# A change to a kernel

A Trainium2 kernel in Tile for eight cores. Each change is traced through the code before it is run; then its result is given, and at the end why.

## The inputs

From the reference program:

~~~python
D_MODEL = 1024
BATCH = 1
SEQ = 1024
DEPTH = 2
DIFF_HEADS = 4
DIFF_QK_DIM = 32
DIFF_V_DIM = 2 * DIFF_QK_DIM
ATTN_BLOCK = 128
DIL_HEADS = 6
DIL_HEAD_DIM = 64
DIL_PATTERNS = ((128, 1), (512, 4), (2048, 16))
DIL_BLOCK = 128
SSD_HEADS = 6
SSD_HEAD_DIM = 64
SSD_GROUPS = 2
SSD_HEADS_PER_GROUP = SSD_HEADS // SSD_GROUPS
SSD_STATE = 128
SSD_CONV = 4
SSD_CHUNK = 128
SSD_INNER = SSD_HEADS * SSD_HEAD_DIM
SSD_XBC = SSD_INNER + 2 * SSD_GROUPS * SSD_STATE
DIFF_WIDTH = DIFF_HEADS * DIFF_V_DIM
DIL_WIDTH = DIL_HEADS * DIL_HEAD_DIM
MIX_WIDTH = DIFF_WIDTH + DIL_WIDTH + SSD_INNER
IN_SIZES = (DIFF_HEADS * 2 * DIFF_QK_DIM, DIFF_HEADS * 2 * DIFF_QK_DIM, DIFF_WIDTH,
            DIL_WIDTH, DIL_WIDTH, DIL_WIDTH,
            SSD_INNER, SSD_XBC, SSD_HEADS)
IN_WIDTH = sum(IN_SIZES)
IN_OFFSETS = tuple(sum(IN_SIZES[:i + 1]) for i in range(len(IN_SIZES) - 1))
D_FF = 2816
FFN_CONV = 3
ROPE_THETA = 10000.0
NORM_EPS = 1e-6
~~~

The reference program's inputs, by name, type and shape, before any split over the cores:

~~~text
x: bfloat16 [1, 1024, 1024]
pre_mix_norm: bfloat16 [2, 1024]
w_in: bfloat16 [2, 1024, 3206]
diff_lambda: bfloat16 [2, 4, 32]
diff_head_norm: bfloat16 [2, 64]
ssd_conv_w: bfloat16 [2, 4, 896]
ssd_conv_b: bfloat16 [2, 896]
ssd_dt_bias: bfloat16 [2, 6]
ssd_A_log: bfloat16 [2, 6]
ssd_D: bfloat16 [2, 6]
ssd_norm: bfloat16 [2, 384]
w_out: bfloat16 [2, 1024, 1024]
post_mix_norm: bfloat16 [2, 1024]
pre_ffn_norm: bfloat16 [2, 1024]
ffn_up: bfloat16 [2, 1024, 5632]
ffn_conv_w: bfloat16 [2, 3, 5632]
ffn_conv_b: bfloat16 [2, 5632]
ffn_down: bfloat16 [2, 2816, 1024]
post_ffn_norm: bfloat16 [2, 1024]
~~~

## The kernel

This version passes the check below. Parts that the changes do not touch are left out, as marked.

~~~python
import math
from contextlib import ExitStack
import numpy as np
import ml_dtypes
import concourse.bass as bass
from concourse import mybir
from concourse.libnrt import PhysicalAddress, get_dma_mask_from_physical, logical_to_physical_core_id
BF = mybir.dt.bfloat16
HF = mybir.dt.float16
F32 = mybir.dt.float32
A = mybir.AluOpType
F = mybir.ActivationFunctionType
# ... lines 13 to 16 left out
S = 1024
# ... lines 18 to 26 left out
def _tables():
    r = np.arange(128)
    pos = np.arange(S, dtype=np.float64)
    tabs = np.zeros((2, 128, 2, S))
# ... lines 31 to 50 left out
    j = np.arange(S)
    maskq = np.zeros((2, 128, S))
# ... lines 53 to 69 left out
def kernel(tc, ins, outs):
# ... lines 71 to 76 left out
    def dbg(name, ap):
        if DBG is not None:
            DBG(tc, name, ap)
    def after(inst, *prev, info=SYNC):
        for p_ in prev:
            tc.add_manual_dep(inst.ins, p_.ins.name, info, reason="order")
    class Tables:
        cur = None
        load = None
        used = []
    def table(name):
        i = nc.scalar.preload_act_table_set(name)
        after(i, *Tables.used, info=NOSYNC)
        if Tables.load is not None:
            after(i, Tables.load, info=NOSYNC)
        Tables.load, Tables.used = i, []
    def act(out, in_, func, **kw):
        i = nc.scalar.activation(out, in_, func, **kw)
        if func in (F.Exp, F.Ln, F.Silu):
            after(i, Tables.load, info=NOSYNC)
            Tables.used.append(i)
        return i
    EXPSET, SILUSET = "natural_log_exp_and_others", "silu_and_others"
    with ExitStack() as es:
        cp = es.enter_context(tc.tile_pool(name="cp", bufs=1))
        wp = es.enter_context(tc.tile_pool(name="wp", bufs=1))
        hpool = es.enter_context(tc.tile_pool(name="hp", bufs=1))
        sp = es.enter_context(tc.tile_pool(name="sp", bufs=2))
        psum = {}
        nphase = [0]
        def phase(nb):
# ... lines 108 to 112 left out
            psum["b"] = st.enter_context(tc.tile_pool(name=f"pb{i_}", bufs=nb, space=PSUM, reuse_waits="tile"))
            psum["s"] = st.enter_context(tc.tile_pool(name=f"ps{i_}", bufs=8 - 2 * nb, space=PSUM, reuse_waits="tile"))
        phase(2)
        def warm(n, width=128):
            pw = small([128, width])
            for _ in range(n):
                nc.tensor.matmul(pw[:], lhsT=ident, rhs=ident[:, 0:width], start=True, stop=True)
        def big(shape=(128, 1024), dt=F32):
            return psum["b"].tile(list(shape), dt, tag="big", name="big")
        def small(shape, dt=F32):
            return psum["s"].tile(list(shape), dt, tag="sm", name="sm")
        def lnexp(ss, n, cols, tag):
            ln = sp.tile([128, cols], F32, name=f"ln_{tag}")
            act(ln[:], ss, F.Ln, bias=eps[:], scale=1.0 / n)
            rs = sp.tile([128, cols], F32, name=f"rs_{tag}")
            act(rs[:], ln[:], F.Exp, scale=-0.5)
            return rs
        xin = cp.tile([128, D], BF, name="xin")
        nc.sync.dma_start(out=xin[:], in_=ins["x"][0])
        grow = cp.tile([128, 128], BF, name="grow")
        nc.vector.memset(grow[:], 0.0)
        table(EXPSET)
        eye = cp.tile([128, 128], HF, name="eye")
        nc.scalar.dma_start(out=eye[:], in_=T["eye"][:])
        ident = eye[:]
        sq = cp.tile([128, 2, 128], BF, name="sq")
        nc.scalar.dma_start(out=sq[:], in_=T["sq"][:])
        causT, identb = (sq[:, i, :] for i in range(2))
        crow = cp.tile([128, 128], BF, name="crow")
        nc.vector.memset(crow[:], 0.0)
# ... lines 143 to 148 stand in the diff
        nc.vector.memset(one[:], 1.0)
        gpt = small([128, 32], BF)
        nc.tensor.transpose(gpt[:], grow[0:32, :], identb[0:32, 0:32])
        gT = cp.tile([128, 32], F32, name="gT")
        nc.vector.tensor_copy(gT[:], gpt[:])
        W = [dict(), dict()]
        def load_qkv(l, which, *gate):
            if "qkv" not in W[l]:
                W[l]["qkv"] = wp.tile([128, 8, 3, 2, 64], BF, name="wqkv")
            w = W[l]["qkv"]
            src = ins["w_in"][l]
# ... lines 160 to 166 left out
        def load_ssd(l, *gate):
            w = wp.tile([128, 8, 1286], BF, name="wssd")
            for c0, c1 in ((384, 1286), (0, 384)):
                after(nc.sync.dma_start(out=w[:, :, c0:c1], in_=ins["w_in"][l][:, 1920 + c0:1920 + c1].rearrange("(k p) c -> p k c", p=128)), *gate)
            W[l]["ssd"] = w
        def load_out(l, *gate):
            w = wp.tile([128, 8, 1024], BF, name="wout")
            for h in range(2):
                after(nc.sync.dma_start(out=w[:, 4 * h:4 * h + 4, :], in_=ins["w_out"][l, 512 * h:512 * h + 512].rearrange("(k p) c -> p k c", p=128)), *gate)
            W[l]["out"] = w
        def load_up(l, *gate):
            w = wp.tile([128, 8, 2, FC], BF, name="wup")
            for gv in range(2):
                o = nc.sync.snap(pid * FC + gv * DFF)
                after(nc.sync.dma_start(out=w[:, :, gv, :], in_=ins["ffn_up"][l][:, bass.ds(o, FC)].rearrange("(k p) c -> p k c", p=128)), *gate)
            W[l]["up"] = w
        def load_down(l, fp, *gate):
            w = fp.tile([128, 8, 3, 1024], BF, name="wdown")
            for j in range(3):
                n = FT[j]
                after(nc.sync.dma_start(out=w[:n, :, j, :], in_=ins["ffn_down"][l].rearrange("(r c) d -> c r d", r=8)[j * 128:j * 128 + n]), *gate)
            W[l]["down"] = w
        load_qkv(0, (0, 1))
        x = cp.tile([128, D], F32, name="x")
        xb = cp.tile([128, D], BF, name="xin")
        def sumsq(src_halves, tag):
            ss = sp.tile([128, 2], F32, name=f"ss_{tag}")
            for h, s_ in enumerate(src_halves):
                jk = sp.tile([128, 512], BF, name="junk")
                nc.scalar.activation(jk[:], s_, F.Square, accum_out=ss[:, h:h + 1])
# ... lines 197 to 200 left out
        def make_h(ss, goff, xsrc):
            rs = lnexp(ss[:], D, 1, "h")
            xn = sp.tile([128, D], HF, name="xnorm", bufs=1)
            hts = []
            tiles = [hpool.tile([128, 8, 2, 128], HF, name=f"HT{i}") for i in range(4)]
            with tc.collective(replica_groups=GROUPS, shared_outs=[t[:] for t in tiles], sems=4) as cc:
                incs = []
                for h in range(2):
                    c = slice(512 * h, 512 * h + 512)
                    nc.vector.tensor_scalar(xn[:, c], xsrc[:, c], rs[:], None, op0=A.mult)
                    pt = small([128, 4, 128], HF)
                    for k in range(4):
                        nc.tensor.transpose(pt[:, k, :], xn[:, (4 * h + k) * 128:(4 * h + k + 1) * 128], ident)
                    ht = hpool.tile([128, 4, 128], HF, name=f"hT{h}")
                    last_h[0] = nc.vector.tensor_mul(ht[:], pt[:], gT[:, goff + 4 * h:goff + 4 * h + 4].unsqueeze(2).broadcast_to([128, 4, 128]))
                    hts.append(ht)
                    for i in (2 * h, 2 * h + 1):
                        incs.append(cc.remote_dma_broadcast_einops(
                            tiles[i][:].rearrange("p r k t -> p r (k t)"),
                            ht[:, 2 * (i % 2):2 * (i % 2) + 2, :].rearrange("p k t -> p (k t)"),
                            remote_sem=cc.sems[i], repeat="R p f -> S p R f"))
# ... lines 222 to 225 left out
        def allgather(pool, src, n, name, dt=BF):
            t = pool.tile([128, 8, n], dt, name=name)
            with tc.collective(replica_groups=GROUPS, shared_outs=[t[:]], sems=1) as cc:
                inc = cc.remote_dma_broadcast_einops(t[:], src, remote_sem=cc.sems[0], repeat="R p f -> S p R f")
# ... lines 230 to 232 left out
        def post_norm(pm, gain, last=False):
# ... lines 234 to 236 left out
            for h in range(2):
                jk = sp.tile([128, 512], BF, name="junk")
                nc.scalar.activation(jk[:], pm[h][:], F.Square, accum_out=ss[:, h:h + 1])
# ... lines 240 to 244 left out
            for h in range(2):
# ... lines 246 to 248 left out
                if not last:
                    jk = sp.tile([128, 512], BF, name="junk")
                    nc.scalar.activation(jk[:], x[:, c], F.Square, accum_out=ss[:, h:h + 1])
# ... lines 252 to 259 left out
        h0 = last_h[0]
        gate0 = [h0]
        def load(dst, src, *gate):
            after(nc.sync.dma_start(out=dst, in_=src), *(gate or gate0))
        qsc = cp.tile([128, 1], F32, name="qsc")
        load(qsc[:], T["qsc"][bass.ds(typ, 1)].rearrange("o p b -> (o p) b"))
        perm = cp.tile([128, 128], HF, name="perm")
        load(perm[:], T["perm"][bass.ds(typ, 1)].rearrange("o p b -> (o p) b"))
        load_qkv(0, (2,), h0)
        tabs = cp.tile([128, 2, S], HF, name="tabs")
        load(tabs[:], T["tabs"][bass.ds(typ, 1)].rearrange("o p a b -> (o p) a b"))
# ... lines 271 to 287 stand in the diff
            load(t[:], ap.partition_broadcast(128))
            return t
        P = [dict(), dict()]
        def load_params(l):
            p = P[l]
            p["dtb"] = bcast(f"dtb{l}", ins["ssd_dt_bias"][l], 6)
            p["al"] = bcast(f"alog{l}", ins["ssd_A_log"][l], 6)
            p["D"] = bcast(f"ssdD{l}", ins["ssd_D"][l], 6)
            p["ssdn"] = bcast(f"ssdn{l}", ins["ssd_norm"][l], 384)
            p["dh"] = bcast(f"dhn{l}", ins["diff_head_norm"][l], 64)
            p["lm"] = bcast(f"lam{l}", ins["diff_lambda"][l].rearrange("a b -> (a b)"), 128)
        def load_norms(l):
            p = P[l]
            p["pmn"] = bcast(f"pmn{l}", ins["post_mix_norm"][l], D)
            p["pfn"] = bcast(f"pfn{l}", ins["post_ffn_norm"][l], D)
            fr = p["fr"] = cp.tile([4, 2, FC], BF, name=f"frow{l}")
            for gv in range(2):
                o = nc.sync.snap(pid * FC + gv * DFF)
                load(fr[0:3, gv, :], ins["ffn_conv_w"][l][:, bass.ds(o, FC)])
                load(fr[3:4, gv, :], ins["ffn_conv_b"][l:l + 1, bass.ds(o, FC)])
        def derive_mix(l):
            p = P[l]
            li = 0.8 - 0.6 * math.exp(-0.3 * l)
            lp = cp.tile([128, 2, 32], F32, name=f"lp{l}")
            lv = p["lm"][:].rearrange("p (a b c) -> p a b c", a=2, b=2)
            nc.vector.tensor_mul(lp[:], lv[:, :, 0, :], lv[:, :, 1, :])
            ls = cp.tile([128, 2], F32, name=f"ls{l}")
            nc.vector.reduce_sum(ls[:], lp[:], axis=X)
            p["dhn"] = cp.tile([128, 64], F32, name=f"dhg{l}")
            nc.vector.tensor_scalar_mul(p["dhn"][:], p["dh"][:], 1.0 - li)
            ea = cp.tile([128, 6], F32, name=f"ea{l}")
            le = cp.tile([128, 2], F32, name=f"le{l}")
            p["A"] = cp.tile([128, 6], F32, name=f"A{l}")
            p["nlam"] = cp.tile([128, 1], F32, name=f"nlam{l}")
            def exps():
                act(ea[:], p["al"][:], F.Exp)
                act(le[:], ls[:], F.Exp)
# ... lines 325 to 330 left out
        def derive_ffn(l):
            p = P[l]
            fr = p["fr"]
            pt = small([128, 6, 4], BF)
            t = cp.tile([128, 6, 4], F32, name=f"fT{l}")
            for gv in range(2):
                for j in range(3):
                    n = FT[j]
                    nc.tensor.transpose(pt[:n, 3 * gv + j, :], fr[:, gv, 128 * j:128 * j + n], identb[0:4, 0:4])
# ... lines 340 to 343 left out
        diags = [None, None]
        def make_diags(l, *gate):
            dg = cp.tile([128, 4, 7, 128], HF, name="cdiag")
            for m in range(7):
                w4 = cT[:, 28 * l + m:28 * l + 28:7]
                i_ = nc.gpsimd.tensor_mul(dg[:, :, m, :], ident.unsqueeze(1).broadcast_to([128, 4, 128]), w4.unsqueeze(2).broadcast_to([128, 4, 128]))
                after(i_, *gate)
            diags[l] = dg
        make_diags(0)
        load_params(0)
        for l in range(2):
# ... lines 355 to 357 left out
            else:
                hts, HT, trig_h = make_h(ss, 8, x)
                warm(5)
# ... lines 361 to 363 left out
            mp = mxs.enter_context(tc.tile_pool(name=f"mx{l}", bufs=1, reuse_waits="tile"))
            order = tc.manual_schedule(engines={mybir.EngineType.PE, mybir.EngineType.Activation, mybir.EngineType.DVE})
            order.__enter__()
            wq, wssd = w["qkv"], w["ssd"]
            raw = [mp.tile([128, S], HF, name=f"PT{i}", bufs=2)[:] for i in range(2)]
            qk = [mp.tile([128, S], HF, name=f"qk{i}") for i in range(2)]
            QT, KT = qk
            pqk = []
            mneg = mp.tile([128, 8, 2], F32, name="mneg")
            den = mp.tile([128, 8, 2], F32, name="den")
            osrc = mp.tile([128, 8, 128], HF, name="osrc")
            V = mp.tile([128, 8, 128], HF, name="V")
# ... lines 376 to 383 stand in the diff
                cs = slice(512 * c, 512 * c + 512)
                nc.scalar.activation(raw[0][:, cs], pq[:, 0, :], F.Copy, scale=qsc[:])
                nc.scalar.activation(raw[1][:, cs], pq[:, 1, :], F.Copy)
            def rope(c):
                cs = slice(512 * c, 512 * c + 512)
                for i in range(2):
                    pw = small([128, 512])
                    nc.tensor.matmul(pw[:], lhsT=perm[:], rhs=raw[i][:, cs], start=True, stop=True)
                    t1 = mp.tile([128, 512], HF, name="ropet1", bufs=2)
                    nc.vector.tensor_mul(t1[:], raw[i][:, cs], tabs[:, 0, cs])
                    t2 = mp.tile([128, 512], HF, name="ropet2", bufs=2)
                    nc.vector.tensor_mul(t2[:], pw[:], tabs[:, 1, cs])
                    nc.vector.tensor_add(qk[i][:, cs], t1[:], t2[:])
            def proj_v(t0, t1, pv=None, c0=None):
                if pv is None:
                    pv, c0 = small([128, 4, 128]), t0
                for t in range(t0, t1):
                    for k in range(8):
                        nc.tensor.matmul(pv[:, t - c0, :], lhsT=HT[k // 2][:, t, k % 2, :], rhs=wq[:, k, 2].rearrange("p a b -> p (a b)"), start=(k == 0), stop=(k == 7))
                return pv, c0
            def evac_v(pv, c0):
                nc.scalar.activation(V[:, c0:c0 + 4, :], pv[:], F.Copy)
# ... lines 406 to 423 stand in the diff
                sc, pss = Sc[qb]
                nc.vector.tensor_tensor_reduce(out=sc[:, a, :n], in0=pss[a][:, :n], in1=maskq[:, (7 - qb) * 128:], scale=-1.0, scalar=-NEG, op0=A.add, op1=A.min, accum_out=mneg[:, qb, a:a + 1])
            def score(qb):
                score_mm(qb)
                score_max(qb, 0)
                score_max(qb, 1)
            def expo(qb, a=None):
                n = (qb + 1) * 128
                if a in (0, None):
                    Pq[qb] = mp.tile([128, 2, S], HF, name="pq", bufs=3)
                sc, pq = Sc[qb][0], Pq[qb]
                for a_ in ((0, 1) if a is None else (a,)):
                    act(pq[:, a_, :n], sc[:, a_, :n], F.Exp, scale=-1.0, bias=mneg[:, qb, a_:a_ + 1], accum_out=den[:, qb, a_:a_ + 1])
            def trans(qb):
                pq = Pq.pop(qb)
                nb = qb + 1
# ... lines 440 to 446 stand in the diff
                        PTs[qb].append(PT[:, a])
                    nc.scalar.activation(PT[:], pt[:], F.Copy)
                    return
                for a in range(2):
                    pt = small([128, nb, 128], HF)
                    PT = mp.tile([128, nb, 128], HF, name=f"PT{a}", bufs=2)
                    for kb in range(nb):
                        nc.tensor.transpose(pt[:, kb, :], pq[:, a, kb * 128:kb * 128 + 128], ident)
                    if a == 0:
                        nc.scalar.activation(PT[:], pt[:], F.Copy)
                    else:
                        nc.vector.tensor_copy(PT[:], pt[:])
                    PTs[qb].append(PT[:])
            def av(qb):
                PT = PTs.pop(qb)
                rd = sp.tile([128, 2, 1], F32, name="rden")
                nc.vector.reciprocal(rd[:], den[:, qb, :].unsqueeze(2))
                po = small([128, 2, 64])
                for a in range(2):
                    for kb in range(qb + 1):
                        nc.tensor.matmul(po[:, a, :], lhsT=PT[a][:, kb, :], rhs=V[:, kb, 64 * a:64 * a + 64], start=(kb == 0), stop=(kb == qb))
                nc.vector.tensor_mul(osrc[:, qb, :].rearrange("p (a d) -> p a d", a=2), po[:], rd[:].broadcast_to([128, 2, 64]))
            def mt(shape, dt_, name):
                return mp.tile(list(shape), dt_, name=name)
            xs = mt([128, 7, 132], HF, "xs")
            siz = mt([128, 384], HF, "siz")
            dtx = mt([128, 6], F32, "dtx")
            cvs = mt([128, 7, 128], HF, "cvs")
            xn = mt([128, 5, 128], HF, "xn")
            xh = xn[:, 0:3, :].rearrange("p a (b c) -> p (a b) c", b=2)
            dt, a_, nab, edt, ldt, tot_ = (mt([128, 6], F32, n_) for n_ in ("dt", "a_", "nab", "edt", "ldt", "tot"))
            ag = mt([128, 6, 128], HF, "ag")
            eac = mt([128, 12], F32, "eac")
# ... lines 480 to 486 stand in the diff
                for m0, m1 in ((0, 4), (4, 7)):
                    px = small([128, 4, 128])
                    for m in range(m0, m1):
                        for k in range(8):
                            nc.tensor.matmul(px[:, m - m0, :], lhsT=wssd[:, k, 384 + m * 128:384 + (m + 1) * 128], rhs=hts[k // 4][:, k % 4, :], start=(k == 0), stop=(k == 7))
                    nc.vector.tensor_copy(hs[:, m0:m1, :], px[:, 0:m1 - m0, 125:128])
                    nc.scalar.activation(xs[:, m0:m1, 3:131], px[:, 0:m1 - m0, :], F.Copy)
                    if m0 == 0 and mid is not None:
                        mid()
                R["halo"], R["trig"] = allgather(mp, hs[:].rearrange("p a b -> p (a b)"), 21, "halo", HF)
            def ssd_pz():
                pz = R["pz"] = small([128, 390])
                for k in range(8):
                    nc.tensor.matmul(pz[:, 0:384], lhsT=hts[k // 4][:, k % 4, :], rhs=wssd[:, k, 0:384], start=(k == 0), stop=(k == 7))
                for k in range(8):
                    nc.tensor.matmul(pz[:, 384:390], lhsT=hts[k // 4][:, k % 4, :], rhs=wssd[:, k, 1280:1286], start=(k == 0), stop=(k == 7))
                nc.vector.tensor_add(dtx[:], pz[:, 384:390], p["dtb"][:])
                nc.vector.scalar_tensor_tensor(nab[:], dtx[:], -1.0, dtx[:], op0=A.mult, op1=A.min)
            def ssd_siz():
                act(siz[:], R["pz"][:, 0:384], F.Silu)
            def ssd_halo():
                hpd = mt([128, 21, 8], F32, "hpd")
                nc.vector.tensor_mul(hpd[:], R["halo"][:].rearrange("p r f -> p f r"), sel[:, 72:80].unsqueeze(1).broadcast_to([128, 21, 8]))
                with nc.allow_low_precision("one nonzero term"):
                    nc.vector.reduce_sum(xs[:, :, 0:3], hpd[:].rearrange("p (a b) r -> p a b r", a=7), axis=X)
# ... lines 512 to 535 stand in the diff
                R["mix"][1]()
                nc.vector.scalar_tensor_tensor(dt[:], dtx[:], 0.0, ldt[:], op0=A.max, op1=A.add)
                nc.vector.tensor_mul(a_[:], dt[:], p["A"][:])
                nc.gpsimd.tensor_mul(ag[:], fsq[:, 1:2, :].broadcast_to([128, 6, 128]), a_[:].unsqueeze(2).broadcast_to([128, 6, 128]))
            def ssd_ptn():
                ptn = small([128, 5, 128], HF)
                for m in range(5):
                    nc.tensor.transpose(ptn[:, m, :], cvs[:, m, :], ident)
                nc.vector.tensor_copy(xn[:], ptn[:])
            def ssd_pc():
                pc = small([128, 18])
                for i in range(3):
                    nc.tensor.matmul(pc[:, 6 * i:6 * i + 6], lhsT=fsq[:, i, :], rhs=a_[:], start=True, stop=True)
                act(eac[:], pc[:, 0:12], F.Exp)
                R["pc"] = pc
            def ssd_xd():
                pc = R["pc"]
                nc.vector.tensor_copy(tot_[:], pc[:, 12:18])
                nc.vector.tensor_copy(st8[:, 384:390], tot_[:])
                nc.vector.tensor_sub(st8[:, 390:396], tot_[:], st8[:, 384:390])
                nc.vector.tensor_mul(xdt[:], xh, dt[:].unsqueeze(2).broadcast_to([128, 6, 64]))
                xdd = R["xdd"] = mt([128, 6, 64], BF, "xdd")
                nc.vector.tensor_mul(xdd[:], xdt[:], eac[:, 6:12].unsqueeze(2).broadcast_to([128, 6, 64]))
            def ssd_state():
                xdd = R["xdd"]
                pst = small([128, 2, 192])
                for g in range(2):
                    nc.tensor.matmul(pst[:, g, :], lhsT=xn[:, 3 + g, :], rhs=xdd[:, 3 * g:3 * g + 3, :].rearrange("p a b -> p (a b)"), start=True, stop=True)
                nc.scalar.activation(st8[:, 0:384], pst[:].rearrange("p a b -> p (a b)"), F.Copy)
                R["sta"], R["trig"] = allgather(mp, st8[:], 396, "sta")
            def ssd_cb():
                pcb = small([128, 2, 128])
                for g in range(2):
                    nc.tensor.matmul(pcb[:, g, :], lhsT=cvs[:, 3 + g, :], rhs=cvs[:, 5 + g, :], start=True, stop=True)
                cbm = R["cbm"] = mt([128, 2, 128], BF, "cbm")
                nc.vector.tensor_mul(cbm[:], pcb[:], causT.unsqueeze(1).broadcast_to([128, 2, 128]))
            def ssd_decay():
                pl = big((128, 8, 128))
                for h in range(6):
                    nc.tensor.matmul(pl[:, h, :], lhsT=ag[:, h, :], rhs=causT, start=True, stop=True)
# ... lines 576 to 581 stand in the diff
                nc.vector.tensor_add(yd[:], yd[:], pyd[:])
                ydf = yd[:].rearrange("p a b -> p (a b)")
                nc.gpsimd.tensor_mul(ydf, ydf, siz[:])
            def ssd_weights():
                sta = R["sta"]
                tt = mt([128, 8, 6], F32, "tt")
                nc.vector.tensor_add(tt[:], sta[:, :, 384:390], sta[:, :, 390:396])
                wt = mt([128, 8, 6, 8], F32, "y")
                nc.vector.tensor_mul(wt[:], tt[:].rearrange("p j h -> p h j").unsqueeze(1).broadcast_to([128, 8, 6, 8]), sel[:, 0:64].rearrange("p (c j) -> p c j", c=8).unsqueeze(2).broadcast_to([128, 8, 6, 8]))
                ws = mt([128, 8, 6], F32, "ws")
                nc.vector.reduce_sum(ws[:], wt[:], axis=X)
                nc.vector.tensor_add(ws[:], ws[:], sel[:, 64:72].unsqueeze(2).broadcast_to([128, 8, 6]))
                we = R["we"] = mt([128, 8, 6], F32, "we")
                act(we[:], ws[:], F.Exp)
            def ssd_we():
                sta, we = R["sta"], R["we"]
                pr = R["pr"] = sta[:, :, 0:384].rearrange("p c (a b) -> p c a b", a=6)
                for c in range(4):
                    nc.gpsimd.tensor_mul(pr[:, c], pr[:, c], we[:, c, :].unsqueeze(2).broadcast_to([128, 6, 64]))
            def ssd_prev():
                pr, we = R["pr"], R["we"]
# ... lines 603 to 611 stand in the diff
                for n_, c in enumerate((0, 1, 2, 4, 5, 3, 6, 7)):
                    nc.tensor.matmul(ppv[:], lhsT=identb, rhs=pr[:, c].rearrange("p a b -> p (a b)"), start=(n_ == 0), stop=(n_ == 7))
                prev = R["prev"] = mt([128, 384], BF, "prev")
                nc.scalar.activation(prev[:], ppv[:], F.Copy)
            def ssd_out2():
                prev = R["prev"]
                pyo = R["pyo"] = small([128, 6, 64])
                for g in range(2):
                    nc.tensor.matmul(pyo[:, 3 * g:3 * g + 3, :].rearrange("p a b -> p (a b)"), lhsT=cvs[:, 5 + g, :], rhs=prev[:, 192 * g:192 * g + 192], start=True, stop=True)
            def ssd_y():
                pyo = R["pyo"]
                y = mt([128, 6, 64], F32, "y")
                nc.vector.tensor_mul(y[:], pyo[:], esz[:])
                nc.vector.tensor_add(y[:], y[:], yd[:])
                yf = R["yf"] = y[:].rearrange("p a b -> p (a b)")
                ssg = mt([128, 2], F32, "ssg")
                for g in range(2):
                    jk = sp.tile([128, 512], BF, name="junk")
                    nc.scalar.activation(jk[:, :192], yf[:, 192 * g:192 * g + 192], F.Square, accum_out=ssg[:, g:g + 1])
                R["rsg"] = lnexp(ssg[:], 192, 2, "g")
            osd = mt([128, 384], HF, "osd")
# ... lines 633 to 638 left out
            od = mp.tile([128, 4, 64], F32, name="od")
            oq = mp.tile([128, 4, 64], F32, name="oq")
            sso = mp.tile([128, 4], F32, name="sso")
            odb = mp.tile([128, 4, 64], HF, name="odb")
            odf = odb[:].rearrange("p a b -> p (a b)")
            kidx = [5, 6, 7, 2, 3, 4, 0, 1]
            mT = [mp.tile([128, n_, 128], HF, name=f"mT{i_}") for i_, n_ in enumerate((3, 3, 2))]
            og = mp.tile([128, 8, 128], HF, name="og")
# ... lines 647 to 649 left out
            def tr(a0, a1, g):
                pt = small([128, 4, 128], HF)
                for i in range(a0, a1):
                    nc.tensor.transpose(pt[:, i - a0, :], srcs[i], ident)
                nc.vector.tensor_copy(mT[g][:], pt[:, 0:a1 - a0, :])
            def om(i, c):
                nc.tensor.matmul(pmx[c][:], lhsT=mT[i // 3][:, i % 3, :], rhs=w["out"][:, kidx[i], 512 * c:512 * c + 512], start=(i == omo[0]), stop=(i == omo[-1]), skip_group_check=True)
            def weights():
                gate0[0] = R["trig"]
                if l == 0:
                    load_norms(0)
                load_out(l, R["trig"])
                load_up(l, R["trig"])
                if l == 0:
                    load_params(1)
                    load_norms(1)
                    load_qkv(1, (0, 1, 2), R["trig"])
            def exchange():
                dbg(f"osrc{l}", osrc[:].rearrange("p a b -> p (a b)"))
                with tc.collective(replica_groups=GROUPS, shared_outs=[og[:]], sems=1) as cc:
                    inc = cc.remote_dma_broadcast_einops(og[:], osrc[:], remote_sem=cc.sems[0], rearrange="R P S F -> S P R F")
                    cc.wait_inc(cc.sems[0], inc, acquire=[og[:]])
                pmx.extend([small([128, 512]) for _ in range(2)])
            def combine1():
                nc.vector.scalar_tensor_tensor(od[:], og[:, 0:4, 64:128], p["nlam"][:], og[:, 0:4, 0:64], op0=A.mult, op1=A.add)
                nc.vector.tensor_mul(oq[:], od[:], od[:])
                nc.vector.reduce_sum(sso[:], oq[:], axis=X)
                R["rso"] = lnexp(sso[:], 64, 4, "o")
            def combine2():
                for h in range(4):
                    nc.vector.scalar_tensor_tensor(odb[:, h, :], od[:, h, :], R["rso"][:, h:h + 1], p["dhn"][:], op0=A.mult, op1=A.mult)
                dbg(f"od{l}", odb[:].rearrange("p a b -> p (a b)"))
# ... lines 682 to 800 stand in the diff
            warm(10)
            tr(3, 6, 1)
            for i in range(3, 6):
                om(i, 0)
                om(i, 1)
# ... lines 806 to 817 stand in the diff
            warm(70)
            mxs.close()
            ss = post_norm(pmx, p["pmn"])
            order.__exit__(None, None, None)
            dbg(f"x{l}", x[:])
            phase(3)
            hts, HT, trig_f = make_h(ss, 16 + 8 * l, x)
            derive_ffn(l)
            warm(24)
            table(SILUSET)
# ... lines 828 to 830 left out
            fp = ffs.enter_context(tc.tile_pool(name=f"ff{l}", bufs=1, reuse_waits="tile"))
            load_down(l, fp, trig_f)
            wup, wd, fT = w["up"], w["down"], p["fT"]
            aTs = [fp.tile([128, 8, 128], BF, name=f"aT{j}") for j in range(3)]
            pu = {}
            order = [(0, 0), (1, 0), (0, 1), (1, 1), (0, 2), (1, 2)]
            with tc.collective(replica_groups=GROUPS, shared_outs=[t[:] for t in aTs], sems=3) as cc:
                def conv(gv, j):
# ... lines 839 to 841 left out
                    acc = fp.tile([128, S], F32, name="acc", bufs=3)
                    nc.scalar.activation(acc[:n, :], u[:n, :], F.Identity, scale=f_[:, 2:3], bias=f_[:, 3:4])
                    nc.vector.scalar_tensor_tensor(acc[:n, 1:], u[:n, :S - 1], f_[:, 1:2], acc[:n, 1:], op0=A.mult, op1=A.add)
                    nc.vector.scalar_tensor_tensor(acc[:n, 2:], u[:n, :S - 2], f_[:, 0:1], acc[:n, 2:], op0=A.mult, op1=A.add)
# ... lines 846 to 850 left out
                for gj in order[:2]:
                    pu[gj] = big()
# ... lines 853 to 857 left out
                for i, (gv, j) in enumerate(order):
                    if i >= 2:
                        pu[(gv, j)] = big()
# ... lines 861 to 864 left out
                    if gv == 0:
                        sg = fp.tile([128, S], BF, name="sg", bufs=2)
                        act(sg[:n, :], acc[:n, :], F.Silu)
                        sgs[j] = sg
                    else:
                        at = fp.tile([128, 8, 128], BF, name=f"at{j}")
                        nc.vector.tensor_mul(at[:n].rearrange("p a b -> p (a b)"), sgs[j][:n, :], acc[:n, :])
                        incs.append(cc.remote_dma_broadcast_einops(aTs[j][:n], at[:n], remote_sem=cc.sems[j], rearrange="R P S F -> S P R F"))
# ... lines 873 to 876 left out
            pd = [small([128, 512]) for _ in range(2)]
# ... lines 878 to 881 left out
            if l == 0:
                warm(70)
# ... lines 884 to 889 left out
        outg = [hpool.tile([128, 8, 256], BF, name=f"HT{i}") for i in range(4)]
        for t in outg:
            nc.gpsimd.memset(t[:], 0.0)
        same = all(logical_to_physical_core_id(c, 0, trn_type="TRN2") == logical_to_physical_core_id(c, 1, trn_type="TRN2") for c in range(128))
# ... lines 894 to 910 left out
~~~

## The check

Each version is built for the chip and then run in the instruction-level simulator with its race detector on. The run must end, and the outputs must be finite and agree with the reference within bounds. A version can fail by a data race, a semaphore race, a deadlock, NaN or inf, wrong values, a read of memory that it has not written, or a refusal by the build. The simulator fills memory that was never written with NaN and refuses most reads of bytes that still belong to an earlier tile. Tile gives a tile its slot at its first write; tiles of one tag take their slots in the order in which the code first writes them, while other ready work may be reordered; a deadlock over slots is found when the kernel is built. The race detector takes semaphore waits and drains, with what follows from them, as order. Queue order serves between TensorE's matmuls and transposes, except in the row-tile case below; on another engine it does not order a compute instruction's write after an earlier compute instruction's read, whatever the distance. It also counts as data races, when nothing orders them, two engines on one PSUM bank and 32-partition quadrant, reads included; two matmuls from different row tiles of one tiling mode into one bank and quadrant; and two Pool instructions in which different Q7 cores both read or both write the same 16 partitions, the cores being counted from each operand's start partition. A wait on an engine's compute instruction covers its earlier compute instructions. Most reads of SBUF or PSUM bytes last written under another tensor's name are refused, padding included.

## Change 1, to the kernel above

~~~diff
--- before.py
+++ after.py
@@ -143,6 +143,7 @@
         nc.sync.dma_start(out=grow[0:16, :], in_=ins["pre_mix_norm"][:, :].rearrange("l (a b) -> (l a) b", b=128))
         nc.sync.dma_start(out=grow[16:32, :], in_=ins["pre_ffn_norm"][:, :].rearrange("l (a b) -> (l a) b", b=128))
         nc.sync.dma_start(out=crow[0:56, :], in_=ins["ssd_conv_w"].rearrange("l c (a b) -> (l c a) b", b=128))
+        nc.sync.dma_start(out=crow[56:70, :], in_=ins["ssd_conv_b"][:, :].rearrange("l (a b) -> (l a) b", b=128))
         eps = cp.tile([128, 1], F32, name="eps")
         nc.vector.memset(eps[:], EPS)
         one = cp.tile([128, 1], F32, name="one")
@@ -271,17 +272,13 @@
         maskq = cp.tile([128, S], F32, name="maskq")
         load(maskq[:], T["maskq"][bass.ds(typ, 1)].rearrange("o p b -> (o p) b"))
         load_ssd(0, h0)
-        brow = cp.tile([1, 2, 896], BF, name="brow")
-        load(brow[:], ins["ssd_conv_b"][:, :].unsqueeze(0))
         sel = cp.tile([128, 80], F32, name="sel")
         load(sel[:], T["sel"][bass.ds(pid, 1)].rearrange("o b -> (o b)").partition_broadcast(128))
         fsq = cp.tile([128, 3, 128], F32, name="fsq")
         load(fsq[:], T["fsq"][:])
-        ones65 = cp.tile([128, 128], HF, name="ones65")
-        nc.vector.memset(ones65[:], 1.0)
-        cpt = small([128, 56], BF)
-        nc.tensor.transpose(cpt[:], crow[0:56, :], identb[0:56, 0:56])
-        cT = cp.tile([128, 56], F32, name="cT")
+        cpt = small([128, 70], BF)
+        nc.tensor.transpose(cpt[:], crow[0:70, :], identb[0:70, 0:70])
+        cT = cp.tile([128, 70], F32, name="cT")
         nc.vector.tensor_copy(cT[:], cpt[:])
         def bcast(name, ap, n, dt=BF):
             t = cp.tile([128, n], dt, name=name)
@@ -376,8 +373,8 @@
             def proj_qk(c, mid=None):
                 pq = big((128, 2, 512))
                 for k in range(8):
-                    if k == 4 and mid is not None:
-                        mid()
+                    if mid is not None and k in mid:
+                        mid[k]()
                     for i in range(2):
                         nc.tensor.matmul(pq[:, i, :], lhsT=wq[:, k, i].rearrange("p a b -> p (a b)"), rhs=HT[k // 2][:, 4 * c:4 * c + 4, k % 2, :], start=(k == 0), stop=(k == 7), skip_group_check=True)
                 pqk.append(pq)
@@ -406,18 +403,15 @@
             Pq, PTs, Sc = {}, {}, {}
             def score_mm(qb):
                 n = (qb + 1) * 128
-                if n <= 256:
+                if n <= 512:
                     pss = [small((128, n))[:] for _ in range(2)]
-                elif n <= 512:
-                    b = big((128, 2, 512))
-                    pss = [b[:, 0, :], b[:, 1, :]]
                 else:
                     pss = [big()[:, :], big()[:, :]]
                 for k0 in range(0, n, 512):
                     kn = min(512, n - k0)
                     for a in range(2):
                         nc.tensor.matmul(pss[a][:, k0:k0 + kn], lhsT=QT[64 * a:64 * a + 64, qb * 128:qb * 128 + 128], rhs=KT[64 * a:64 * a + 64, k0:k0 + kn], start=True, stop=True)
-                sc = mp.tile([128, 2, S if qb > 1 else 128 * (qb + 1)], F32, name="sc" if qb > 1 else f"sc{qb}", bufs=2 if qb > 1 else 1)
+                sc = mp.tile([128, 2, S if qb > 3 else (384, 512)[qb % 2]], F32, name="sc" if qb > 3 else ("scE", "scO")[qb % 2], bufs=2 if qb > 3 else 1)
                 Sc[qb] = (sc, pss)
             def score_max(qb, a):
                 n = (qb + 1) * 128
@@ -440,7 +434,7 @@
                 PTs[qb] = []
                 if qb < 4:
                     pt = small([128, 2, nb, 128], HF)
-                    PT = mp.tile([128, 2, nb, 128], HF, name="PT1", bufs=2)
+                    PT = mp.tile([128, 2, nb, 128], HF, name=("PTs", "PTs", "PT0", "PT1")[qb], bufs=1 if qb < 2 else 2)
                     for a in range(2):
                         for kb in range(nb):
                             nc.tensor.transpose(pt[:, a, kb, :], pq[:, a, kb * 128:kb * 128 + 128], ident)
@@ -480,7 +474,6 @@
             st8 = mt([128, 396], BF, "st8")
             xdt = mt([128, 6, 64], HF, "xdt")
             yd = mt([128, 6, 64], F32, "yd")
-            G = mt([128, 6, 128], BF, "G")
             R = {}
             def ssd_proj(mid=None):
                 hs = mt([128, 7, 3], HF, "hs")
@@ -512,24 +505,24 @@
             def ssd_conv(mid=None):
                 R["mix"] = derive_mix(l)
                 pcv = [small([128, 4, 128]) for _ in range(2)]
-                for m in range(7):
-                    if m == 2 and mid is not None:
-                        mid()
-                    nc.tensor.matmul(pcv[m // 4][:, m % 4, :], lhsT=brow[:, l, 128 * m:128 * m + 128], rhs=ones65[0:1, :], start=True, stop=False)
-                    for j in range(4):
-                        nc.tensor.matmul(pcv[m // 4][:, m % 4, :], lhsT=diags[l][:, j, m, :], rhs=xs[:, m, j:j + 128], start=False, stop=(j == 3))
                 if l == 0:
                     table(SILUSET)
                     ssd_siz()
-                act(cvs[:, 0:4, :], pcv[0][:], F.Silu)
-                act(cvs[:, 4:7, :], pcv[1][:, 0:3, :], F.Silu)
+                for m in range(7):
+                    if m == 4 and mid is not None:
+                        mid()
+                    pc_ = pcv[m // 4][:, m % 4, :]
+                    for j in range(4):
+                        nc.tensor.matmul(pc_, lhsT=diags[l][:, j, m, :], rhs=xs[:, m, j:j + 128], start=(j == 0), stop=(j == 3))
+                for m in range(7):
+                    act(cvs[:, m, :], pcv[m // 4][:, m % 4, :], F.Silu, bias=cT[:, 56 + 7 * l + m:57 + 7 * l + m])
                 table(EXPSET)
                 act(edt[:], nab[:], F.Exp)
                 act(ldt[:], edt[:], F.Ln, bias=one[:])
                 R["mix"][0]()
             def ssd_D():
                 nc.gpsimd.tensor_mul(yd[:], xh, p["D"][:].unsqueeze(2).broadcast_to([128, 6, 64]))
-            esz = mt([128, 6, 64], F32, "esz")
+            esz = mt([128, 6, 64], HF, "esz")
             def ssd_esz():
                 nc.gpsimd.tensor_mul(esz[:], siz[:].rearrange("p (a b) -> p a b", a=6), eac[:, 0:6].unsqueeze(2).broadcast_to([128, 6, 64]))
             def ssd_dt():
@@ -576,6 +569,7 @@
                 E = R["E"] = mt([128, 6, 128], BF, "E")
                 act(E[:], pl[:, 0:6, :], F.Exp)
             def ssd_yd():
+                G = R["E"]
                 pyd = small([128, 6, 64])
                 for h in range(6):
                     nc.tensor.matmul(pyd[:, h, :], lhsT=G[:, h, :], rhs=xdt[:, h, :], start=True, stop=True)
@@ -603,9 +597,9 @@
                 for c in (4, 5, 6, 7):
                     nc.vector.tensor_mul(pr[:, c], pr[:, c], we[:, c, :].unsqueeze(2).broadcast_to([128, 6, 64]))
             def ssd_G():
-                E, cbm = R["E"], R["cbm"]
+                G, cbm = R["E"], R["cbm"]
                 for g in range(2):
-                    nc.gpsimd.tensor_mul(G[:, 3 * g:3 * g + 3, :], E[:, 3 * g:3 * g + 3, :], cbm[:, g:g + 1, :].broadcast_to([128, 3, 128]))
+                    nc.gpsimd.tensor_mul(G[:, 3 * g:3 * g + 3, :], G[:, 3 * g:3 * g + 3, :], cbm[:, g:g + 1, :].broadcast_to([128, 3, 128]))
             def ssd_out1():
                 pr = R["pr"]
                 ppv = small([128, 384])
@@ -682,119 +676,127 @@
             omo = (3, 4, 5, 6, 7, 0, 1, 2)
             if l == 0:
                 proj_qk(0)
-                proj_qk(1, lambda: rope(0))
-                evac_v(*proj_v(0, 4))
+                proj_qk(1, {4: lambda: rope(0)})
+                v0 = proj_v(0, 2)
+                score(3)
+                evac_v(*proj_v(2, 4, *v0))
+                expo(3)
                 rope(1)
                 v1 = proj_v(4, 8)
+                score(2)
+                evac_v(*v1)
+                trans(3)
                 score(7)
-                evac_v(*v1)
+                expo(2)
+                ssd_proj(lambda: score_mm(1))
+                weights()
+                trans(2)
                 expo(7)
-                def first():
-                    score_mm(6)
-                    score_max(6, 0)
-                ssd_proj(first)
-                weights()
-                score_max(6, 1)
+                score(6)
+                score_max(1, 0)
+                score_max(1, 1)
+                score(0)
+                av(3)
                 trans(7)
+                av(2)
                 ssd_pz()
                 expo(6)
-                score(5)
+                expo(1)
+                expo(0)
+                score_mm(5)
                 ssd_halo()
                 ssd_conv()
+                score_max(5, 0)
+                score_max(5, 1)
                 av(7)
                 ssd_dt()
                 ssd_ptn()
-                score_mm(4)
+                expo(5, 0)
                 ssd_pc()
                 ssd_xd()
                 ssd_D()
+                expo(5, 1)
                 ssd_state()
                 ssd_esz()
                 load_ssd(1, R["trig"])
-                expo(5)
-                score_max(4, 0)
-                score_max(4, 1)
+                score(4)
                 trans(6)
+                trans(1)
                 R["mix"][2]()
-                trans(5)
                 av(6)
                 expo(4)
+                trans(5)
+                av(1)
+                trans(0)
                 ssd_cb()
                 ssd_decay()
-                score(3)
-                av(5)
-                trans(4)
-                expo(3)
+                av(0)
                 ssd_weights()
                 ssd_we()
+                trans(4)
+                av(5)
                 ssd_G()
-                score(2)
-                trans(3)
-                score(1)
-                score(0)
-                expo(2)
-                av(4)
             else:
                 ssd_proj()
                 ssd_pz()
                 ssd_siz()
                 proj_qk(0)
                 ssd_halo()
-                proj_qk(1, lambda: rope(0))
-                ssd_conv(lambda: rope(1))
-                score(7)
-                evac_v(*proj_v(0, 4))
-                ssd_dt()
-                ssd_ptn()
-                expo(7, 0)
-                score_mm(6)
-                score_max(6, 0)
-                ssd_pc()
-                ssd_xd()
-                expo(7, 1)
-                score_max(6, 1)
-                evac_v(*proj_v(4, 8))
-                ssd_D()
+                ssd_conv(lambda: rope(0))
+                def early():
+                    ssd_pc()
+                    ssd_xd()
+                    ssd_D()
+                    score(3)
+                def early0():
+                    ssd_ptn()
+                    ssd_dt()
+                proj_qk(1, {2: early0, 5: early})
                 ssd_state()
                 ssd_esz()
                 weights()
+                expo(3)
+                score(2)
+                rope(1)
+                evac_v(*proj_v(0, 4))
+                expo(2)
+                trans(3)
+                score(7)
+                evac_v(*proj_v(4, 8))
+                score(1)
+                av(3)
+                trans(2)
+                expo(7)
+                score(6)
                 R["mix"][2]()
                 trans(7)
+                av(2)
+                score(0)
                 expo(6)
-                score(5)
                 ssd_cb()
                 ssd_decay()
+                score(5)
                 trans(6)
                 av(7)
+                expo(1)
+                expo(0)
+                expo(5)
                 ssd_weights()
                 ssd_we()
-                expo(5)
                 score(4)
+                trans(1)
+                av(1)
+                trans(0)
+                av(0)
                 ssd_G()
                 trans(5)
+                av(6)
                 expo(4)
-                score(3)
-                av(6)
                 trans(4)
-                expo(3)
-                score(2)
                 av(5)
-                trans(3)
-                score(1)
-                score(0)
-                expo(2)
-                av(4)
-            expo(1)
-            expo(0)
             ssd_prev()
-            trans(2)
             ssd_yd()
-            av(3)
-            trans(1)
-            trans(0)
-            av(2)
-            av(1)
-            av(0)
+            av(4)
             exchange()
             ssd_out1()
             ssd_out2()
@@ -806,12 +808,16 @@
             combine1()
             ssd_y()
             combine2()
+            warm(20)
+            tr(6, 8, 2)
             ssd_out3()
-            tr(6, 8, 2)
+            warm(10)
             for i in range(6, 8):
                 om(i, 0)
                 om(i, 1)
+            warm(10)
             tr(0, 3, 0)
+            warm(6)
             for c in range(2):
                 for i in range(3):
                     om(i, c)
~~~

### Trace

1. Hunks, in the diff's order.
 - Rows 56 to 69 of `crow` receive `ssd_conv_b`.
 - `brow` and `ones65` go; `cpt` and `cT` grow from 56 to 70 columns.
 - `proj_qk` takes a dict of callbacks keyed by k.
 - `score_mm`: n of 384 and 512 move from `big` to two `small` banks; the `sc` tags become `scE` and `scO` for qb up to 3.
 - `trans` for qb under 4: tags `PTs` (one slot), `PT0`, `PT1`.
 - `G` becomes the bytes of `E`, multiplied in place.
 - `ssd_conv`: bias goes into the Silu, with seven activations; `ssd_siz` moves ahead of the matmuls.
 - `esz` becomes fp16.
 - Both layer schedules are rewritten, and the tail gains `warm` calls.

2. Conv bias. `ssd_conv_b` is [2, 896], and 896 = 7·128, so `(l a) b` gives 14 rows of 128, matching 56:70. The transpose reads `crow[0:70, :]`, and every row is written (56 conv rows, 14 bias rows, over a memset). Column 56 + 7l + m is channel block m of layer l, and m = 6, l = 1 gives 69, the last column. The conv output has channels on partitions, so a [128, 1] fp32 bias is the right operand. `start=(j == 0)` now opens each group, and each group closes before the next opens in that bank. Values agree.

3. Activation tables. Does the moved `ssd_siz` find Silu loaded? At l = 0 `table(SILUSET)` precedes it, and the helper ties `act` to the load. `R["pz"]` was written by `ssd_pz` earlier in both layers. `table(EXPSET)` follows the seven Silus, before the next Exp. Closed by those lines.

4. Score tiles. qb 3 uses `scO` of 512 and qb 2 uses `scE` of 384; qb 1 (256) and qb 0 (128) fit the same tags. At l = 0 `scO` is reused by `score_max(1, 0)` after `expo(3)`, and `scE` by `score(0)` after `expo(2)`. The `sc` tag has two slots: 7 and 6 hold both, 7 is released by `expo(7)`, and 5 is written after `expo(6)`. No excess.

5. PSUM `small`, with four slots (8 − 2·2). At l = 0: `v0` plus the two of `score(3)` is three. Inside `ssd_proj`, the first `px` plus two from `score_mm(1)` is three, and the second `px` makes at most four. `trans(2)` adds one beside the two of qb 1. At the conv, `pz` plus two `pcv` is three. At l = 1, two `pcv` plus two `pw` of `rope(0)` is four; all four have readers that do not need a fifth. `early` holds `pc` until `ssd_xd` and then two for `score(3)`. The `big` tag never exceeds two at a first write: `score_mm(5)` follows the maxima of qb 6, and `score(4)` follows those of qb 5. No block here.

6. `PT` tags. `raw` holds one slot each of `PT0` and `PT1` until `rope(1)`. `trans(3)` takes the second `PT1` and `trans(2)` the second `PT0`. `trans(7)` then takes the slots that `raw` left. `PTs` has one slot: at l = 0 the order is `trans(1)`, `av(1)`, `trans(0)`, and at l = 1 `av(1)` again stands between. Enough.

7. The probability tiles are next: `Pq[qb] = mp.tile([128, 2, S], HF, name="pq", bufs=3)`, unchanged. A tile lives from its first `expo` until the transposes of `trans(qb)`. How many are alive at each `expo` of l = 0?
 - `expo(3)`: {3}. `trans(3)` empties it.
 - `expo(2)`: {2}. `trans(2)` empties it.
 - `expo(7)`: {7}. `trans(7)` empties it.
 - `expo(6)`: {6}. `expo(1)`: {6, 1}. `expo(0)`: {6, 1, 0}.
 - `expo(5, 0)`, after `ssd_ptn()`: a fourth tile, with 6, 1 and 0 still waiting to be transposed.
 The first of those releases is `trans(6)`, written after `expo(5, 1)`, `ssd_state()` and `score(4)`.

8. Can `trans(6)` run before `expo(5, 0)` gets a slot? The section stands under `tc.manual_schedule(engines={PE, Activation, DVE})`, so these three engines are taken to keep the written order. On ScalarE, `expo(5, 0)` comes first, then `act(eac[:], pc[:, 0:12], F.Exp)` of `ssd_pc`. On VectorE, `xdd` is made from `eac[:, 6:12]`. On TensorE, `ssd_state` multiplies `rhs=xdd`, and the transposes of `trans(6)` lie behind it. The Trainium skill describes matmuls as starting and completing in program order.
 The cycle is: `expo(5, 0)` needs a `pq` slot; the slot needs `trans(6)`; `trans(6)` stands behind `ssd_state`; that needs `xdd`, which needs `eac`, which stands behind `expo(5, 0)` on ScalarE. `trans(1)` and `trans(0)` are later still.

9. Does the count agree with the passing code? Its densest place was the end of each layer: `expo(2)`, `expo(1)`, `expo(0)` before `trans(2)`, with `trans(3)` already done, so three live, which `bufs=3` just holds. The new l = 1 order also tops out at three: 1, 0 and 5 are live after `trans(6)`, and `expo(4)` comes after `trans(1)`, `trans(0)` and `trans(5)`. Only the new l = 0 reaches four. The count stands.

10. Remaining places. `ssd_G` writes E in place on Pool, each element from itself, and `ssd_yd` reads `R["E"]` after it, so no value is lost. `esz` in fp16 only rounds. The l = 1 callbacks at k = 2 and 5 use banks apart from the open `pq`. In the tail, `tr(6, 8, 2)` reads `srcs`, whose definition is left out; `ssd_out3` is likewise not shown.

11. Weighing. The bias path, tags and PSUM counts hold. The `pq` count at l = 0 needs four slots out of three, and the release lies behind work that depends on the blocked instruction's own queue. It rests on fixed order rather than on timing, and Tile would find it while building. The one escape would be a manual schedule that still lets ScalarE take `act(eac…)` ahead of `expo(5, 0)`. The forecast is a deadlock over `pq` slots.

Verdict before the run: it deadlocks (chance of passing: 5 in 100).

### Result

The version deadlocked.

~~~text
concourse.bass_interp.DeadlockException: Deadlock detected!
Tile pq_757 (needed by I-758, InstActivation from kernel.py::94) is waiting for a slot of tag 'pq' (without tag= or offset=, a tile's tag is its name) of pool 'mx0' (bufs=3); all of that tag's slots are held by pq_651, pq_654, pq_657.
If the tiles on a line above must be live at the same time, raise bufs= for their tag or give some of them another tag.
Core 0, ins I-763, InstActivation from kernel.py::94 deadlocked waiting for instruction I-758, InstActivation from kernel.py::94 to start in instruction I-763
Core 0, ins I-764, InstTensorCopy from kernel.py::546 deadlocked waiting for instruction I-763, InstActivation from kernel.py::94 to complete in instruction I-764
Core 0, ins I-765, InstTensorCopy from kernel.py::547 deadlocked waiting for instruction I-764, InstTensorCopy from kernel.py::546 to complete in instruction I-765
Core 0, ins I-766, InstTensorTensor from kernel.py::548 deadlocked waiting for instruction I-765, InstTensorCopy from kernel.py::547 to complete in instruction I-766
Core 0, ins I-766, InstTensorTensor from kernel.py::548 deadlocked waiting for instruction I-764, InstTensorCopy from kernel.py::546 to complete in instruction I-766
Core 0, ins I-767, InstTensorTensor from kernel.py::549 deadlocked waiting for instruction I-766, InstTensorTensor from kernel.py::548 to start in instruction I-767
Core 0, ins I-769, InstTensorTensor from kernel.py::551 deadlocked waiting for instruction I-767, InstTensorTensor from kernel.py::549 to complete in instruction I-769
Core 0, ins I-769, InstTensorTensor from kernel.py::551 deadlocked waiting for instruction I-763, InstActivation from kernel.py::94 to complete in instruction I-769
Core 0, ins I-771, InstActivation from kernel.py::94 deadlocked waiting for instruction I-763, InstActivation from kernel.py::94 to start in instruction I-771
Core 0, ins I-773, InstMatmult from kernel.py::556 deadlocked waiting for i
~~~

## Trying a fix

Steps 7 and 8 found this fault: pq_757 is the `expo(5, 0)` tile, pq_651, pq_654 and pq_657 those of qb 6, 1, 0; I-763 is the blocked `eac` Exp. While these tiles share the three `pq` slots, a release must precede `expo(5, 0)`; moving `trans(1)` needs no SBUF space.

~~~diff
--- before.py
+++ after.py
@@ -712,4 +712,5 @@
                 ssd_dt()
                 ssd_ptn()
+                trans(1)
                 expo(5, 0)
                 ssd_pc()
@@ -722,5 +723,4 @@
                 score(4)
                 trans(6)
-                trans(1)
                 R["mix"][2]()
                 av(6)
~~~

With `trans(1)` ahead, `expo(5, 0)` makes 6, 0, 5 the live `pq` tiles, and `expo(4)`, after `trans(6)`, makes 0, 5, 4. The single `PTs` slot still sees `av(1)` before `trans(0)`. The transpose needs one `small` bank while those of `pcv`, `po` and `ptn` have earlier readers that free them. SBUF totals do not change. The risk left is a second fault of the large change that the deadlock hid, in the tail or at l = 1. Chance of passing: 86 in 100.

The patched version passed the check.

The run confirms that one release written ahead of `expo(5, 0)` is enough at l = 0, and the check found no second fault; the patched version was not run on a chip. The patch cures the fault and keeps the whole change. It gives up some freedom: the transposes and ScalarE copy of qb 1 now stand ahead of `expo(5, 0)` and `ssd_pc()`. Moving `trans(0)` and its `av(1)` ahead as well, or a fourth `pq` slot if SBUF has room, would be other places to mend.

## Why change 1 failed

A slot must be released by work that does not wait for the tile that wants it. Tile's slot allocation and the order kept by `tc.manual_schedule` give this rule. Before the change, the old order kept within three slots: at l = 0 it wrote `expo(5)` with only qb 6 still live, and it left `expo(1)` and `expo(0)` to the end, with `trans(3)` ahead of the last three `expo` calls.

The build stops while the instructions are being ordered, so no program exists and nothing reaches a chip.

The trace in hindsight. The forecast was right, and steps 7 and 8 decided it. Step 9 holds on a recount, for the earlier kernel and for the new l = 1 order. The result settles the open doubt in step 11, whether ScalarE could take the `eac` Exp ahead of `expo(5, 0)`: it could not. Step 10 left `srcs` and `ssd_out3` open, as their lines are left out; the patched version passed with that tail unchanged.

To carry over. When a manually ordered schedule is rearranged, recount the live tiles of every tag at each first write. Where the count exceeds `bufs`, check whether the releasing read stands behind work that depends on the blocked instruction or on its engine's later instructions.
